# A change to a kernel

A Trainium2 kernel in raw Bass. Each change is traced through the code before it is run; then its result is given, and at the end why.

## The inputs

From the reference program:

~~~python
D_MODEL = 2048
BATCH = 1
SEQ = 256
DEPTH = 1
CHUNK = 64
N_MIXERS = 4
CONV_KERNEL = 31
LN_EPS = 1e-5
RWKV_HEAD_DIM = 64
RWKV_HEADS = D_MODEL // RWKV_HEAD_DIM
DECAY_LORA = 96
AAA_LORA = 96
GATE_LORA = 256
GN_EPS = 64e-5
SHORT_KERNEL = 3
FOX_HEAD_DIM = 128
FOX_HEADS = D_MODEL // FOX_HEAD_DIM
Q_BLOCK = 128
D_FF = 4 * D_MODEL
RMS_EPS = 1e-6
D_MIX = D_MODEL
D_POOL = D_MIX // 2
POOL_WINDOWS = (2, 4, 8, 16)
N_POOL_GROUPS = len(POOL_WINDOWS)
POOL_GROUP = D_POOL // N_POOL_GROUPS
D_ATTN = D_MIX - D_POOL
N_HEADS = 8
HEAD_DIM = D_ATTN // N_HEADS
IDX_HEADS = 16
IDX_DIM = 64
INDEXER_SCALE = (IDX_HEADS * IDX_DIM) ** -0.5
MAX_TOPK = 256
N_BUCKETS = 32
MAX_DISTANCE = 128
PEER_HEADS = 8
PEER_KEYS = 128
N_EXPERTS = PEER_KEYS * PEER_KEYS
PEER_QDIM = 256
PEER_HALF = PEER_QDIM // 2
PEER_TOPK = 16
PEER_CHUNK = 128
ALPHA = (2 * DEPTH) ** 0.25
BETA = (8 * DEPTH) ** -0.25
NEG_INF = -1e30
D_IN = sum(SPLIT_SIZES)
_drawn_inputs = setup_inputs
def setup_inputs(seed=0):
    out = dict(first_inputs(seed))
    for name, value in second_inputs(seed + 1).items():
        if name != "x":
            out[name + "_2"] = value
    return out
def setup_inputs(seed=0):
    import zlib
    import numpy as np
    out = dict(_drawn_inputs(seed))
    spreads = {}
    factors = {'norm1_g': 3.041,
     'cc_b_in': 3.117,
     'cc_ln_g': 2.944,
     'cc_ln_b': 3.298,
     'ln2_b_2': 2.79,
     'norm2_g': 3.358,
     'cc_dw_b': 3.354,
     'cc_b_out': 3.996}
    for name, (base, spread) in spreads.items():
        noise = np.random.default_rng([zlib.crc32(name.encode()), seed]).standard_normal(out[name].shape)
        drawn = base * np.exp(spread * noise) if base else spread * noise
        out[name] = __import__('jax').numpy.asarray(drawn.astype(out[name].dtype))
    for name, factor in factors.items():
        out[name] = (out[name] * factor).astype(out[name].dtype)
    return out
~~~

## The kernel

This version passes the check below. Parts that the changes do not touch are left out, as marked.

~~~python
from contextlib import ExitStack
import concourse.bass as bass
from concourse import mybir
F32 = mybir.dt.float32
F32R = mybir.dt.float32r
U32 = mybir.dt.uint32
ACT = mybir.ActivationFunctionType
ALU = mybir.AluOpType
AX = mybir.AxisListType.X
P = 128
TOK = 256
NT = TOK // P
D = 2048
KT = D // P
D_FF = 4 * D
TAPS = 31
PAD = TAPS - 1
PE_TAPS, LAST_TAPS = 2, 11
CONV_STEPS = 2 * (TAPS - PE_TAPS + 2)
LAST_STEPS = 2 * (TAPS - LAST_TAPS + 1)
LN_EPS, RMS_EPS = 1e-5, 1e-6
ALPHA = 2 ** 0.25
HEADS = 8
IDX_HEADS = 16
IDX_DIM = 64
IDX_SCALE = (IDX_HEADS * IDX_DIM) ** -0.5
TOPK = 64
NEG = -1e30
TAKEN = -3e38
WINDOWS = (2, 4, 8, 16)
BUCKETS = 32
PEER_HEADS = 8
PEER_TOPK = 16
KEYS = 128
SLOTS = PEER_HEADS * PEER_TOPK
RING = 8
DENSE = 1344
CUTS = (0, 512, 1024, DENSE)
PIECES = len(CUTS) - 1
EARLY = CUTS[2]
REST = D - DENSE
V_SLOTS = 5
V_ROWS = 6
G_IN, G_OUT, G_MLP, G_PROJ, G_MIX, G_QRY, G_END = 0, 8, 12, 44, 54, 58, 62
SUBS = 8
PARTS = 4
PART = TOK // 2 // PARTS
HALF = SLOTS // 2
SHARE = HALF // PARTS
PART_ROWS = ("s0 s1 s2 s3 r0 r1 r2 r3 " * 2
             + "s0 s1 s2 s3 x1 x2 r2 r3 " * 2
             + "s0 s1 s2 s3 x1 x2 x3 s0 s1 s2 s3 x1 x2 x3 x4 s0 "
# ... lines 53 to 59 stand in the diff
C_ID, C_ONE, C_IOTA, C_CAUSAL, C_CNT, C_HOT, C_ALPHA, C_END = 0, 128, 256, 384, 896, 1920, 2304, 2432
V_N1, V_N2, V_FIN, V_BV, V_BG, V_DWB, V_LNG, V_LNB, V_BOUT, V_L1G, V_L1B, V_PSC, V_END = (
    0, 16, 32, 48, 64, 80, 96, 112, 128, 144, 160, 176, 184)
PROJ_ORDER = (8, 9, 0, 1, 4, 5, 2, 3, 6, 7)
CHOSEN = ((0, 0, 0), (0, 0, 1), (0, 1), (0, 2), (1, 0, 0), (1, 0, 1), (0, 3), (1, 1), (1, 2), (1, 3))
SCORED = ((0, 0, 0), (1, 0, 0), (0, 0, 1), (1, 0, 1), (0, 1), (1, 1), (0, 2), (1, 2), (0, 3), (1, 3))
def build(nc, a, out):
    with ExitStack() as ctx:
        def sem(name):
            return ctx.enter_context(nc.semaphore(name))
        def at(name, offset, shape, dtype=F32):
            return nc.alloc_sbuf_tensor_at(name, [shape[0], *shape[1:]], dtype, offset=offset)
        KB = 1024
        base = (nc.sbuf_base + 63) // 64 * 64
        o_x, o_t, o_ah, o_al = base, base + 16 * KB, base + 32 * KB, base + 48 * KB
        o_raw, o_hi, o_lo = base + 64 * KB, base + 96 * KB, base + 112 * KB
        o_z = base + 128 * KB
        o_c = o_z + 64 * KB
        X = at("X", o_x, [P, KT, TOK])
        T = at("T", o_t, [P, KT, TOK])
        fold = T[:, KT - 4:KT]
        A = at("A", o_ah, [P, 2, KT, TOK], F32R)
        assert o_al == o_ah + KT * TOK * 4
        A_hi, A_lo = A[:, 0], A[:, 1]
        raw = at("raw", o_raw, [P, 4, 4, 512])
        w_hi = at("w_hi", o_hi, [P, 4, 2, 512], F32R)
        w_lo = at("w_lo", o_lo, [P, 4, 2, 512], F32R)
        cst = at("cst", o_c, [P, C_END])
        o = o_c + C_END * 4
        VT = at("VT", o, [P, V_END]); o += V_END * 4
        dwT = at("dwT", o, [P, KT, 32]); o += KT * 32 * 4
        mean_sb = at("mean_sb", o, [P, TOK]); o += TOK * 4
        root = at("root", o, [P, TOK]); o += TOK * 4
        rstd = at("rstd", o, [P, TOK]); o += TOK * 4
        rb = at("rb", o, [BUCKETS, HEADS]); o += 64
        warm = at("warm", o, [P, 8]); o += 64
        assert o <= nc.sbuf_usable_end, (o, nc.sbuf_usable_end)
        ident = cst[:, C_ID:C_ID + P]
        ones = cst[:, C_ONE:C_ONE + P]
        alpha_id = cst[:, C_ALPHA:C_ALPHA + P]
        xnat = at("xnat", o_z + 16 * KB, [P, NT, D])
        xsc = at("xsc", o_z + 32 * KB, [P, NT, D])
        dwn = at("dwn", o_z + 56 * KB, [P, D // 4])
        vecs = at("vecs", o_al + 8 * KB, [P, 2, P])
        rbB = at("rbB", o_z + 44 * KB, [BUCKETS, HEADS, P])
        xstat = at("xstat", o_al + 13 * KB, [P, NT, 8])
        brow = at("brow", o_z + 32 * KB, [P, HEADS, 384])
        Z = at("Z", o_z, [P, KT, TOK])
        B = at("B", o_z + 16 * KB, [P, 2, KT, TOK], F32R)
        B_hi, B_lo = B[:, 0], B[:, 1]
        upad = at("upad", o_z + 48 * KB, [P, 2, PAD + TOK])
        sig = at("sig", o_z + 51 * KB, [P, 2, TOK])
        diag = at("diag", o_z + 53 * KB, [P, 2, LAST_TAPS, P])
        relu = at("relu", o_z + 48 * KB, [P, 4, TOK])
        sq = at("sq", o_z + 52 * KB, [P, 4, TOK])
        tile_sum = at("tile_sum", o_z + 56 * KB, [P, TOK])
        rstd2 = at("rstd2", o_z + 57 * KB, [P, TOK])
        xsq = at("xsq", o_z + 58 * KB, [P, 4, TOK])
        proj = at("proj", o_z, [P, 40, TOK])
        wt = at("wt", o_z + 48 * KB, [P, KT, IDX_DIM + IDX_HEADS])
        twice = at("twice", o_z + 54 * KB, [IDX_DIM, 2, IDX_DIM])
        kw = at("kw", o_z + 55 * KB, [IDX_DIM + IDX_HEADS, TOK])
        BT = at("BT", o_z + 40 * KB, [P, HEADS, TOK])
        kidx = at("kidx", o_z + 58 * KB, [P, TOK])
        widx = at("widx", o_z + 59 * KB, [P, NT, IDX_HEADS])
        score = at("score", o_z + 59 * KB + 256, [P, TOK])
        work = at("work", o_z + 60 * KB + 256, [P, TOK])
        keep = at("keep", o_z + 61 * KB + 256, [P, NT, TOK])
        top8 = at("top8", o_z + 63 * KB + 256, [P, 8])
        stat = at("stat", o_z + 63 * KB + 512, [P, 2, HEADS])
        shift = at("shift", o_z + 62 * KB, [P, 2, TOK])
        mix_sum = at("mix_sum", o_z + 56 * KB, [P, TOK])
        L = (at("L0", o_z + 32 * KB, [P, HEADS, P]), at("L1", o_z + 48 * KB, [P, HEADS, TOK]))
        pT = (at("pT0", o_z + 36 * KB, [P, HEADS, P]), at("pT1", o_t, [P, 2 * HEADS, P]))
        poolw = at("poolw", o_t, [P, 4, 2, 256])
        pbuf = at("pbuf", o_t + 8 * KB, [P, 2, 2, 16 + TOK])
        vnat = at("vnat", o_t + 8 * KB, [P, NT, HEADS * P])
        qh = at("qh", o_z, [P, KT // 2, TOK])
        wq_spare = (at("wq_t", o_t, [P, 8, 512]), at("wq_z1", o_z + 8 * KB, [P, 4, 512]), at("wq_z2", o_z + 24 * KB, [P, 4, 512]))
        def query_weight(g, k):
# ... lines 140 to 160 left out
        eid = at("eid", o, [P, NT, SLOTS], U32); o += KB
        o_gate = o
        gate = at("gate", o, [P, NT, SLOTS]); o += KB
        dots = at("dots", o, [P, NT, SLOTS]); o += KB
        gelu = at("gelu", o, [P, NT, SLOTS]); o += KB
        coef = at("coef", o, [P, NT, SLOTS]); o += KB
        eijs = at("eijs", o, [P, NT, 2, SLOTS]); o += 2 * KB
# ... lines 168 to 184 left out
        part_coef = at("part_coef", o_z + 16 * KB - 512, [P, SLOTS])
# ... lines 186 to 219 left out
        bank = [psum(f"bank{m}") for m in range(4)]
# ... lines 221 to 231 left out
        consts_in, cst2_in, rows_in = sems("consts_in", "cst2_in", "rows_in")
# ... lines 233 to 252 left out
        subk_in, subT_ps, subT_ok, hn_ps, hn_ok = sems("subk_in", "subT_ps", "subT_ok", "hn_ps", "hn_ok")
# ... lines 254 to 270 left out
        turned_ps, turned_ok, pe_dot_ps, pe_dot_ok = cst2_in, brow_out, rows_in, consts_in
        TURNED_PS, TURNED_OK, PE_DOT_PS, PE_DOT_OK = 16, 16, 32, 16 * 11
        rowT = at("rowT", o_t, [P, 2, D])
        turn_banks = (bank[0], bank[1], bank[3], misc[0])
        def pe_dot(n):
            return (bank[2], misc[1], misc[2], misc[3])[(n - len(PE_ROWS)) % 4][:, 0:P]
# ... lines 277 to 298 left out
        def _(sp):
# ... lines 300 to 360 left out
            sp.wait_ge(row_used, RING + NT * SLOTS)
# ... lines 362 to 375 left out
        def _(pool):
# ... lines 377 to 398 left out
            def gather(table, t, first, n):
                with pool.Fori(0, n // (2 * RING)) as r:
                    for half in range(2):
                        nc.gpsimd.tensor_copy(ering[:, half, :],
                                              eid[:, t, bass.ds((2 * r + half) * RING + first % SLOTS, RING)]
# ... lines 404 to 411 left out
            def shared_rounds(first, n):
                for N in range(first, first + n):
                    nc.gpsimd.tensor_copy(ering[:, N % 2, :], eid[:, 0, N * RING:N * RING + RING]).then_inc(ering_ok, 1)
                    pool.wait_ge(ering_ok, N + 1)
                    for j in range(RING):
                        pool.wait_ge(row_used, N * RING + j + 1)
                        if (N - 1, j) in PE_ROWS:
                            pool.wait_ge(turned_ps, TURNED_PS + 4 * (PE_ROWS.index((N - 1, j)) + 1))
# ... lines 420 to 422 left out
            for t in range(NT):
                pool.wait_ge(bank_done[3], G_END if t else G_QRY)
                for h in range(2):
                    pool.wait_ge(eid_ok, CHOSEN.index((t, 0, h)) + 1)
                    gather(a["peer_u"][0], t, t * SLOTS + h * SLOTS // 8, SLOTS // 8)
                for g in range(1, 2 if t else 4):
# ... lines 429 to 431 left out
                    else:
                        gather(a["peer_u"][0], t, t * SLOTS + g * SLOTS // 4, SLOTS // 4)
            pool.wait_ge(eid_ok, len(CHOSEN) + 1)
            for n, name in enumerate(PART_ROWS):
                N = SLOTS + HALF + n
# ... lines 437 to 446 left out
                pool.wait_ge(row_used, RING + max([N - RING] + [SLOTS + HALF + m for m in before]) + 1)
# ... lines 448 to 458 left out
            def value_experts(Q, half, t):
                nc.gpsimd.tensor_copy(ering[:, half, :], eid[:, t, bass.ds((Q - t * (SLOTS // RING)) * RING, RING)]
                                      ).then_inc(vring_ok, 1)
                pool.wait_ge(vring_ok, Q + 1)
            V_FIRST = NT * SLOTS // RING
            pool.wait_ge(row_used, RING + NT * SLOTS)
            value_experts(0, 0, 0)
            value_rows(V_FIRST, 0, 0, V_ROWS)
            pool.wait_ge(mat_ok, 2 + 2 * SLOTS // 4)
# ... lines 468 to 470 left out
            pairs = SLOTS // RING // 2
# ... lines 472 to 477 left out
        def _(pe):
# ... lines 479 to 761 left out
                    pe.wait_ge(bank_free[3], G_QRY + 2)
                score(misc[t], t, 0, 2)
            def second_head():
                pe.wait_ge(bank_free[0], G_QRY + 2)
                pe.wait_ge(bank_free[1], G_QRY + 2)
                pe.wait_ge(hn_ok, 4)
                for t in range(NT):
                    score(misc[2 + t], t, 2, 2)
            def key_scores(g):
                def work():
                    pe.wait_ge(bank_free[3], G_QRY + g + 2)
                    pe.wait_ge(hn_ok, 4)
                    if g != 2:
                        pe.wait_ge(key_ok, SCORED.index((1, g - 2) if g == 3 else (1, 0, 1)) + 1)
                    for t in range(NT):
                        score(misc[2 * (g % 2) + t], t, 4 * g, 4)
                return work
            def head_0_queries(t):
                banks = (bank[0], bank[1]) if t == 0 else (bank[2], bank[3])
                for m in range(2):
                    pe.wait_ge(bank_free[2 * t + m], G_QRY + 1)
                for k in range(KT):
                    if t and k == 4:
                        first_head(0)
                    pe.wait_ge(n_out["ln1"], k + 1)
                    pe.wait_ge(raw_in[k // 4], (G_QRY + 9) * 16)
                    for m in range(2):
                        last = nc.tensor.matmul(banks[m][:, 0:P], raw[:, k // 4, k % 4, m * P:(m + 1) * P],
                                                X[:, k, t * P:(t + 1) * P], start=(k == 0), stop=(k == KT - 1))
                        if k == KT - 1:
                            last.then_inc(bank_done[2 + m] if t else fq_ps, 1)
            def head_1_queries(m):
                pe.wait_ge(fq_ok, FQ_OK + m + 1)
                for k in range(KT):
                    last = nc.tensor.matmul(bank[m][:, 0:TOK], raw[:, k // 4, k % 4, (2 + m) * P:(3 + m) * P], X[:, k, :],
                                            start=(k == 0), stop=(k == KT - 1))
                    if m == 1 and k % 2 and k < KT - 1:
                        last.then_inc(sub_used, 1)
                last.then_inc(bank_done[m], 1)
            def queries(g, hooks):
                for s in range(SUBS):
                    if s in hooks:
                        hooks[s]()
                    if g % 2 == 0:
                        pe.wait_ge(raw_in[s // 2], (G_QRY + 10) * 16)
                    elif s == 0:
                        pe.wait_ge(wq_t_in, 16 + 16 * (g // 2 + 1))
                    elif s == 4:
                        pe.wait_ge(wq_z_in, 64 + 32 * (g // 2 + 1))
                    for m in range(4):
                        if s == 0:
                            pe.wait_ge(bank_free[m], G_QRY + g + 1)
                        for k in range(2):
                            kt = 2 * s + k
                            last = nc.tensor.matmul(bank[m][:, 0:TOK],
                                                    query_weight(g, kt)[:, m * P:(m + 1) * P],
                                                    X[:, kt, :], start=(kt == 0), stop=(kt == KT - 1))
                        if s == SUBS - 1:
                            last.then_inc(bank_done[m], 1)
            subkeys_turned()
            head_0_queries(0)
            head_0_queries(1)
            first_head(1)
            head_1_queries(0)
            pe.wait_ge(key_ok, SCORED.index((1, 0, 0)) + 1)
            tokens_turned(0)
            head_1_queries(1)
            second_head()
            queries(1, {})
            for g in range(2, 4):
                queries(g, {2: key_scores(g - 1)})
            key_scores(3)()
            tokens_turned(4)
            pe.sem_inc(quad_ps, 2)
            pe.sem_inc(piece_used, 2 * PIECES)
            def turn_keys(t):
                pe.wait_ge(eid_ok, CHOSEN.index((t, 3)) + 1)
                for k in range(2):
                    last = nc.tensor.transpose(misc[t][:, k * P:(k + 1) * P], eijs[:, t, k, :], ident)
                last.then_inc(keyT_ps, 1)
# ... lines 842 to 848 stand in the diff
                    last = nc.tensor.matmul(acc[t][c][:, 0:CUTS[c + 1] - CUTS[c]], alpha_id,
                                            hnat[:, t, CUTS[c]:CUTS[c + 1]], start=True, stop=False)
                last.then_inc(alpha_ps, 1)
            def part_tokens(q):
                for c in range(4):
                    pe.wait_ge(hn_ok, 9 + max(4 * q + c - 1, 0))
                    nc.tensor.matmul((bank[2], misc[1])[c % 2][:], pick[:, q, :], hnat[:, 1, 512 * c:512 * c + 512],
                                     start=True, stop=True).then_inc(hn_ps, 1)
            def to_parts(src, at_col, n):
                pe.wait_ge(half_ok, n)
                for q in range(PARTS):
                    last = nc.tensor.matmul(bank[3][:, at_col + q * HALF:at_col + (q + 1) * HALF], pick[:, q, :], src,
                                            start=True, stop=True)
                last.then_inc(half_ps, 1)
            def part_weights(q):
                pe.wait_ge(coef_ok, 3 + q)
                pe.wait_ge(mat_ok, 2 + min(TOK // 2 // 4 + q * PART // 4, EARLY_STEPS + 1))
                nc.tensor.matmul(misc[2][:, 0:PART], coef[:, 1, :], ident[:, q * PART:(q + 1) * PART], start=True, stop=False)
                nc.tensor.matmul(misc[2][:, 0:PART], part_coef[:], stack[:], start=False, stop=True).then_inc(coefT_ps, 1)
            def quads(first, rounds):
                with pe.Fori(first, first + rounds) as r:
                    for h in range(2):
                        q = 2 * r + h
                        if 2 * first < EARLY_STEPS:
                            pe.wait_ge(oh_ok, 13 * q + 13)
                        else:
                            pe.wait_ge(oh_ok, 5 * q + (8 * EARLY_STEPS + 5))
                        pe.wait_ge(mat_ok, q + 1)
                        for i in range(4):
                            last = nc.tensor.matmul(misc[2 + h][:, i * P:(i + 1) * P], hot[:, h, 1, i, :],
                                                    hot[:, h, 0, i, :], start=True, stop=True)
                        last.then_inc(quad_ps, 1)
            def row_turned(n):
                r, j = PE_ROWS[n]
                pe.wait_ge(row_in[j], 16 * r + 16)
                for c in range(4):
                    if n:
                        pe.wait_ge(turned_ok, TURNED_OK + 4 * (n - 1) + c + 1)
                    for i in range(4):
                        d = slice((4 * c + i) * P, (4 * c + i + 1) * P)
                        last = nc.tensor.transpose(turn_banks[c][:, i * P:(i + 1) * P], row(0, j)[:, d], ident)
                    last.then_inc(turned_ps, 1)
            def row_dots(n):
                if n >= 4:
                    r, j = PE_ROWS[n - 4]
                    pe.wait_ge(row_used, RING + (r + 1) * RING + j + 1)
                for k in range(KT):
                    if k % 4 == 0:
                        pe.wait_ge(turned_ok, TURNED_OK + 4 * n + k // 4 + 1)
                    last = nc.tensor.matmul(pe_dot(n), rowT[:, n % 2, k * P:(k + 1) * P], X[:, k, 0:P],
                                            start=(k == 0), stop=(k == KT - 1))
                last.then_inc(pe_dot_ps, 1)
            for m in range(4):
                pe.wait_ge(bank_free[m], G_END + 1)
            pe.wait_ge(hn_ok, 8)
            for n, (r, j) in enumerate(PE_ROWS):
                row_turned(n)
                row_dots(n)
            pe.wait_ge(turned_ok, TURNED_OK + 4 * len(PE_ROWS))
            turn_keys(0)
            pe.wait_ge(row_used, RING + (SLOTS // RING - 1) * RING)
            part_tokens(0)
            pe.wait_ge(key_neg_ok, 1)
            alpha_tokens(0)
            turn_weights()
            quads(0, 8)
            to_parts(eid_half[:], 0, 1)
            quads(8, 8)
            to_parts(gate[:, 1, HALF:SLOTS], 256, 2)
            pe.wait_ge(hn_ok, 13)
            turn_keys(1)
            pe.wait_ge(keyT_ok, 1)
            part_tokens(1)
            for q in range(2):
                part_weights(q)
                part_tokens(2 + q)
                if q:
                    pe.wait_ge(half_ok, 3)
                    pe.wait_ge(hn_ok, 9 + 4 * PARTS)
                    alpha_tokens(1)
# ... lines 929 to 935 left out
            pe.wait_ge(mat_ok, 2 + 2 * SLOTS // 4)
# ... lines 937 to 958 left out
        def _(act):
# ... lines 960 to 1277 left out
            for g in range(1, 4):
                if g > 1:
                    group_scores(g - 1)
                for m in range(4):
                    query_out(g, m)
            group_scores(3)
            tokens_out(4)
            def hot_quad(t, r, h):
                q, first = 2 * r + (h + 32 * t), 8 * r + 4 * h
                act.wait_ge(quad_ps, q + 1)
                act.sem_inc(passed, 1)
                for k in range(2):
                    for i in range(4):
                        nc.scalar.activation(hot[:, h, k, i, :], cst[:, C_IOTA:C_IOTA + KEYS], ACT.Abs,
                                             bias=neg_key[:, k, bass.ds(first + i, 1)]).then_inc(oh_ok, 1)
                act.wait_ge(oh_ok, 13 * q + 8)
                act.sem_inc(passed, 1)
                nc.scalar.activation(hot[:, h], hot[:, h], ACT.Relu, bias=cst[:, C_IOTA + 1:C_IOTA + 2], scale=-2.0
                                     ).then_inc(oh_ok, 1)
                act.wait_ge(oh_ok, 13 * q + 9)
                act.sem_inc(passed, 1)
                for i in range(4):
                    nc.scalar.activation(hot[:, h, 0, i, :], hot[:, h, 0, i, :], ACT.Copy,
                                         scale=coefT[:, t, bass.ds(first + i, 1)]).then_inc(oh_ok, 1)
            def weights_out(t, q, r, h):
                act.wait_ge(quad_ps, 2 * r + (h + 8 * q + 32 * t + 3))
                act.sem_inc(passed, 1)
                nc.scalar.copy(wmat[:, t * PARTS + q, :, bass.ds(8 * r + 4 * h, 4)].rearrange("p i n -> p n i"),
                               misc[2 + h][:].rearrange("p (n i) -> p n i", n=4)).then_inc(mat_ok, 1)
            def part_quads(t, q, more):
                with act.Fori(0, 4 if more else 3) as r:
                    for h in range(2):
                        weights_out(t, q, r, h)
                        hot_quad(t, r + (4 * q + 1), h)
                if not more:
                    for h in range(2):
                        weights_out(t, q, 3, h)
            def weigh(t, first, end):
                act.wait_ge(row_used, RING + SLOTS * t + end)
                nc.scalar.activation(gelu[:, t, first:end], dots[:, t, first:end], ACT.Gelu).then_inc(gelu_ok, 1)
            def part_gelu(q):
                weigh(1, HALF + q * SHARE, HALF + (q + 1) * SHARE)
            def part_coefT(q):
                act.wait_ge(coefT_ps, 2 + q)
                nc.scalar.copy(coefT[:, 1, q * PART:(q + 1) * PART], misc[2][:, 0:PART]).then_inc(coefT_ok, 1)
            def part_tokens_out(q):
                for c in range(4):
                    act.wait_ge(hn_ps, 8 + 4 * q + c + 1)
                    nc.scalar.copy(hpart[q % 2][:, 512 * c:512 * c + 512], (bank[2], misc[1])[c % 2][:]).then_inc(hn_ok, 1)
            def keys_out(t):
                act.wait_ge(keyT_ps, t + 1)
                nc.scalar.mul(neg_key[:], misc[t][:, 0:2 * P].rearrange("p (s n) -> p s n", s=2), -1.0).then_inc(key_neg_ok, 1)
                if t:
                    nc.scalar.copy(keyT[:], misc[t][:, 0:2 * P].rearrange("p (s n) -> p s n", s=2)).then_inc(keyT_ok, 1)
                act.wait_ge(key_neg_ok, t + 1)
            def soft(t):
                act.wait_ge(gcen_ok, t + 1)
                nc.scalar.activation(gate[:, t, :], gate[:, t, :], ACT.Exp).then_inc(gexp_ok, 1)
            def value_high(i, cols):
                if cols.start == 0:
                    act.wait_ge(v_in[i % V_SLOTS], 16 * (i // V_SLOTS) + 32)
                    act.wait_ge(piece_used, PIECES * i + 2)
                nc.scalar.copy(v_hi[i % 2][:, cols], v_raw[:, i % V_SLOTS, cols]).then_inc(vhi_ok, 1)
            def weights_high(i):
                act.wait_ge(piece_used, PIECES * i + 3)
                nc.scalar.copy(g_hi[:, i % 2].rearrange("p t (q n) -> p (t q) n", q=PARTS), wmat[:, :, i, :]).then_inc(ghi_ok, 1)
            def row_turned_out(n):
                if n >= 2:
                    act.wait_ge(pe_dot_ps, PE_DOT_PS + n - 1)
                for c in range(4):
                    act.wait_ge(turned_ps, TURNED_PS + 4 * n + c + 1)
                    nc.scalar.copy(rowT[:, n % 2, 512 * c:512 * c + 512], turn_banks[c][:]).then_inc(turned_ok, 1)
            for n, (r, j) in enumerate(PE_ROWS):
                if (r, j) == (SOFT_AT, 3):
                    act.wait_ge(eid_ok, CHOSEN.index((0, 3)) + 1)
                    nc.scalar.copy(pick[:].rearrange("p q (b n) -> p q b n", b=PARTS),
                                   ident.rearrange("p (q n) -> p q n", q=PARTS)
                                   .unsqueeze(2).broadcast_to([P, PARTS, PARTS, PART])).then_inc(hn_ok, 1)
                    soft(0)
                    load_table(ACT.Gelu, 6)
# ... lines 1358 to 1364 stand in the diff
            act.sem_inc(mat_ok, 2)
            act.wait_ge(coefT_ok, 1)
            for h in range(2):
                hot_quad(0, 0, h)
            for q in range(3):
                part_quads(0, q, True)
            soft(1)
            load_table(ACT.Gelu, 4)
            part_quads(0, 3, False)
            keys_out(1)
            weigh(1, 0, HALF)
            act.wait_ge(eid_ok, len(CHOSEN))
            part_tokens_out(1)
            for q in range(2):
                part_gelu(q)
                part_coefT(q)
                part_tokens_out(2 + q)
                act.wait_ge(coefT_ok, 2 + q)
                for h in range(2):
                    hot_quad(1, 4 * q, h)
                part_quads(1, q, False)
            part_gelu(2)
            early, late = slice(0, EARLY), slice(EARLY, DENSE)
            act.wait_ge(row_used, RING + last_use("x2") + 1)
            value_high(0, early)
            value_high(0, late)
            part_coefT(2)
            part_gelu(3)
            for h in range(2):
                weights_out(1, 2, 0, h)
            part_coefT(3)
            for q in range(2, 4):
                with act.Fori(1 if q == 2 else 0, 4) as r:
                    for h in range(2):
                        weights_out(1, q, r, h)
            act.wait_ge(mat_ok, 2 + 2 * SLOTS // 4)
            weights_high(0)
            for i in range(1, 4):
                value_high(i, early)
                weights_high(i)
                value_high(i, late)
            act.wait_ge(coefT_ps, 2 + PARTS)
            nc.scalar.copy(coef[:, 1, :], misc[3][:, 0:P]).then_inc(coefT_ok, 1)
            for i in range(4, KEYS):
                value_high(i, early)
                weights_high(i)
                value_high(i, late)
            load_table(ACT.Sqrt, 5)
            for t in range(NT):
                act.wait_ge(var_ok, t + 1)
                nc.scalar.activation(fstat[:, t, 3:4], fstat[:, t, 2:3], ACT.Sqrt).then_inc(rt_ok, 1)
        @block.vector
        def _(dve):
            step = Steps(dve, dve_step)
            V = nc.vector
            def over_tiles(tile, n):
                return tile.unsqueeze(1).broadcast_to([P, n, tile.shape[1]])
            def normalise(n, src, sums, pair, scaled, low):
                def less_rest(c):
                    first, end = CHUNKS[c]
                    tiles = src[:, first:end, :]
                    step(V.tensor_tensor(tiles, tiles, over_tiles(pair[:, 0, :], end - first), ALU.add))
                dve.wait_ge(n_meansb[n], 3)
                less_rest(0)
                dve.wait_ge(n_var[n], 1)
                V.scalar_tensor_tensor(rstd[:], sums[:, 0:TOK], LN_EPS, pair[:, 1, :], ALU.add, ALU.subtract
                                       ).then_inc(n_eps[n], 1)
                less_rest(1)
                dve.wait_ge(n_root[n], 1)
                step(V.reciprocal(rstd[:], root[:]))
                scaled(0)
                scaled(1)
                for c in range(2, len(CHUNKS)):
                    less_rest(c)
                    low(c - 2)
                    scaled(c)
                for c in range(len(CHUNKS) - 2, len(CHUNKS)):
                    low(c)
            def reciprocal_root(n, ps, eps, done):
                dve.wait_ge(done, 1)
# ... lines 1445 to 1764 left out
            def heads_of(g, head):
                return (1, 2 * g + sum(head)) if head else (2, 2 * g)
# ... lines 1767 to 1819 left out
            rounds = SLOTS // RING
            def pe_row_dot(n, done):
                r, j = PE_ROWS[n]
# ... lines 1823 to 1826 left out
            def expert_dots(t, first, n, j_first=0, j_end=RING):
                for r in range(first, first + n):
                    N = r + t * rounds
                    for j in range(j_first, j_end):
                        if t == 0 and (r - 1, j) in PE_ROWS:
                            pe_row_dot(PE_ROWS.index((r - 1, j)), (row_used, 1) if (r, j) in PE_ROWS else (pe_dot_ok, 1))
                        elif t == 0 and (r, j) in PE_ROWS:
                            dve.wait_ge(row_used, RING + r * RING + j)
                            dve.sem_inc(row_used, 1)
                        if t == 0 and (r, j) in PE_ROWS:
# ... lines 1837 to 1843 left out
            def part_dots(q, first, n):
                dve.wait_ge(hn_ok, 9 + 4 * (q + 1))
                for i in range(q * SHARE + first, q * SHARE + first + n):
                    N = SLOTS + HALF + i
# ... lines 1848 to 1851 left out
            def membership():
                step(V.tensor_reduce(member[:], ident.rearrange("p (b n) -> p b n", b=PARTS), AX, ALU.add), hold=False)
                step(V.tensor_reduce(stack[:], ident.rearrange("p (b n) -> p n b", b=PARTS), AX, ALU.add), hold=False)
                step(V.memset(coef[:, 1, HALF:SLOTS], 0.0), hold=False)
                step(V.memset(part_coef[:], 0.0))
                V.tensor_scalar(rest[:], hnat[:, :, DENSE:D], ALPHA, None, ALU.mult).then_inc(rest_ok, 1)
            def experts_to_parts():
                step(V.scalar_tensor_tensor(eid_half[:], eijs[:, 1, 0, HALF:SLOTS], float(KEYS), eijs[:, 1, 1, HALF:SLOTS],
# ... lines 1860 to 1889 left out
            def part_coefficients(q):
# ... lines 1891 to 1893 left out
                V.tensor_tensor(part_coef[:, HALF:SLOTS].rearrange("p (b s) -> p b s", b=PARTS), part_gate[:, q],
# ... lines 1895 to 1904 left out
            def gathered(n):
                j, N, t = n % RING, NT * rounds + n // RING, n // SLOTS
                dve.wait_ge(row_in[j], 16 * N + 16)
                dve.wait_ge(row_used, N * RING + (RING + j))
                V.scalar_tensor_tensor(rest[:, t, :], vrow[j], coef[:, t, n % SLOTS:n % SLOTS + 1],
# ... lines 1910 to 1931 left out
            coefficients(0, SLOTS)
# ... lines 1933 to 2001 left out
            dve.wait_ge(row_used, (NT + 2) * (SLOTS // RING) * RING + RING)
# ... lines 2003 to 2051 left out
~~~

## The check

Each version is built for the chip and then run in the instruction-level simulator with its race detector on. The run must end, and the outputs must be finite and agree with the reference within bounds. A version can fail by a data race, a semaphore race, a deadlock, NaN or inf, wrong values, a read of memory that it has not written, or a refusal by the build. The simulator fills memory that was never written with NaN and refuses most reads of bytes that still belong to an earlier tile. The race detector takes semaphore waits and drains, with what follows from them, as order. Queue order serves between TensorE's matmuls and transposes, except in the row-tile case below; on another engine it does not order a compute instruction's write after an earlier compute instruction's read, whatever the distance. It also counts as data races, when nothing orders them, two engines on one PSUM bank and 32-partition quadrant, reads included; two matmuls from different row tiles of one tiling mode into one bank and quadrant; and two Pool instructions in which different Q7 cores both read or both write the same 16 partitions, the cores being counted from each operand's start partition. A wait on an engine's compute instruction covers its earlier compute instructions. Most reads of SBUF or PSUM bytes last written under another tensor's name are refused, padding included.

## Change 1, to the kernel above

~~~diff
--- before.py
+++ after.py
@@ -53,7 +53,8 @@
              + "s1 s2 s3 x1 x2 x3 x4 s0 s1 s2 s3 x1 x3 x4 s0 s1").split()
 EARLY_STEPS = TOK // 2 // 4 + 2 * PART // 4
 SOFT_AT = 10
-PE_ROWS = [(r, j) for r in range(4, SLOTS // RING - 1) for j in (3, 5, 7) if (r, j) != (4, 3) and (j != 5 or r in (6, 8, 10, 12))]
+PE_ROWS = [(r, j) for r in range(4, SLOTS // RING - 1) for j in (3, 5, 7) if (r, j) not in ((4, 3), (4, 5))]
+PE_LATE = sum((r + 1, j) not in PE_ROWS for r, j in PE_ROWS)
 SHIFT_TILES = 12
 TO_MEAN = -KT / SHIFT_TILES
 CHUNKS = ((0, 2), (2, 4), (4, 8), (8, 12), (12, 16))
@@ -842,7 +843,7 @@
             acc = ((bank[0], bank[1], misc[0]), (bank[2], bank[3], misc[1]))
             def turn_weights():
                 pe.wait_ge(coef_ok, 1)
-                pe.wait_ge(pe_dot_ok, PE_DOT_OK + 2)
+                pe.wait_ge(pe_dot_ok, PE_DOT_OK + PE_LATE)
                 nc.tensor.transpose(misc[2][:, 0:P], coef[:, 0, :], ident).then_inc(coefT_ps, 1)
             def alpha_tokens(t):
                 for c in range(PIECES):
@@ -1358,7 +1359,7 @@
                 row_turned_out(n)
             keys_out(0)
             part_tokens_out(0)
-            act.wait_ge(pe_dot_ok, PE_DOT_OK + 2)
+            act.wait_ge(pe_dot_ok, PE_DOT_OK + PE_LATE)
             weigh(0, 0, SLOTS)
             act.wait_ge(coefT_ps, 1)
             nc.scalar.copy(coefT[:, 0, :], misc[2][:, 0:P]).then_inc(coefT_ok, 1)
~~~

### Trace

1. The hunks, in order.
 - `PE_ROWS` gains the (r, 5) rows with r odd or 14, and `PE_LATE` is new. This touches the order `n`, `rowT`, the PSUM banks of `pe_dot(n)`, and the counts on `turned_ps`, `turned_ok`, `pe_dot_ps`, `pe_dot_ok` and `row_used`.
 - `turn_weights` on PE waits for `PE_DOT_OK + PE_LATE` instead of `+ 2`, before writing misc[2].
 - ACT takes the same new wait before `weigh(0, 0, SLOTS)`.

2. Lists. SLOTS = 128, so r runs 4..14.
 - Before: 33 - 1 - 7 = 25 rows, ending (13,3) (13,7) (14,3) (14,7) at n = 21..24.
 - After: 33 - 2 = 31 rows. n = 0 is (4,7); then each of r = 5..14 gives 3, 5, 7. Hence (13,7) is n = 27, and (14,3), (14,5), (14,7) are n = 28, 29, 30.

3. `PE_LATE`: does the new wait ever get its count? (r + 1, j) is absent from the list only for r = 14, so it is 3. In round 15, `expert_dots` passes `(pe_dot_ok, 1)` for j = 3, 5, 7, which makes three increments. The old list made six (four at j = 5), which explains why a literal 2 was no exact total there. The new value is reachable and is the last one.

4. Can the denser list deadlock? `row_dots(n)` waits for the consumption of n - 4.
 - First such trip, n = 4 = (6,3): n - 4 = (4,7), so `row_used` 8 + 40 + 8 = 56, reached in round 5 at j = 7.
 - Middle, (9,5): n - 4 = (8,3), consumed in round 9 at j = 3. That needs only earlier dots and rows (9,0..2).
 - Last, n = 30: n - 4 = 26 = (13,5), consumed in round 14 at j = 5.
 DVE there needs dot 26, which PE issued before. The pool's `turned_ps` wait for (N - 1, j) is met by transposes whose preceding `row_dots` wait on earlier DVE positions. No cycle shows in the printed lines. (10,3) is still in the list, so ACT's `SOFT_AT` branch still runs.

5. Chain start at (5,5): (4,5) is absent, so DVE takes the `elif`, with `dve.sem_inc(row_used, 1)`, as it did for (6,5). The count stays one per slot.

6. First banks of `pe_dot`: (0 - 31) % 4 = 1, so n = 0 writes misc[1], where before it was misc[3]. Is it free? PE waits for `hn_ok` 8, which `tokens_out(4)` raises on ACT after `group_scores(3)`, and for every `bank_free`. The body of `group_scores` is left out; the printed order on ACT supports the reuse.

7. Last banks, counted from the end: n = 27 is bank[2], 28 misc[1], 29 misc[2], 30 misc[3]. Before, bank[2] and misc[1] held (13,3) and (13,7), both read by DVE in round 14. Now misc[1] holds (14,3), which `pe_row_dot` consumes in round 15 at j = 3.

8. Who writes misc[1] next? After the row loop: `turn_keys(0)` (misc[0]), then `pe.wait_ge(row_used, RING + (SLOTS // RING - 1) * RING)`, then `part_tokens(0)`, whose c = 1 matmul goes to `misc[1][:]`, all 512 columns. The wait value is 8 + 120 = 128, reached when round 14, j = 7 is counted. DVE has then still to do round 15, j = 0, 1, 2 before it reads misc[1].

9. Does another wait close it?
 - `hn_ok` for c = 1 is 9, raised by ACT's `pick` copy around (10,3).
 - `turned_ok` is ACT's count and covers copies out of `turn_banks`, not DVE's read.
 - `eid_ok` index (0,3) is for a choice that feeds rounds 12 to 15, so it precedes them.
 - `row_dots(30)` only waited for round 14, j = 5.
 - The `pe_dot_ok` wait of 3 would cover the read, but it stands in `turn_weights`, after `part_tokens(0)` and `alpha_tokens(0)`. Even `key_neg_ok` comes after the matmul.
 So nothing orders DVE's read of dot 28 before PE's write to misc[1]. bank[2] for c = 0 holds (13,7), consumed in round 14, and is covered.

10. Consequence. The Trainium skill's PSUM page says a TensorE write and a VectorE read in one bank and quadrant at once collide, with no arbitration in hardware. The detector counts the unordered pair, whatever the timing. Wrong dots could also follow if the write lands first, but the race is present on every schedule. The body of `pe_row_dot` is left out; its name, `pe_dot(n)` and the n - 4 guard place the read there. Forecast: a data race on misc[1] between `part_tokens(0)` and DVE's round 15 read.

Verdict before the run: it fails with a data race (chance of passing: 5 in 100).

### Result

The version failed with a data race.

~~~text
PsumBankConflict: PSUM bank conflict (core 0): DVE READ(misc1) and the earlier PE WRITE(misc1) both use PSUM bank 5, partitions 0-31, and nothing orders them: the earlier instruction is PE instruction #10226 and engine DVE is only synchronized with PE instructions through #10158.
Prior Instruction I-8801 :  PE Matmult wait:S[hn_ok]>=9 out=[dt.float32@misc1_set:[[512, 128], [1, 512]]] in=[dt.float32@hnat_105_set+2560:[[4096, 128], [1, 512]], dt.float32@pick_131_set:[[512, 128], [1, 128]]] start_tensor_calc=True stop_tensor_calc=True tile_size=(128, 128) tile_position=(0, 0)  update:S[hn_ps]++1
Current Instruction I-19771 : DVE TENSOR_TENSOR_REDUCE wait:S[rows_in]>=61 out=[dt.float32@misc1_set:[[512, 128], [1, 128]], dt.float32@dots_123_set+115:[[256, 128], [1, 1]]] in=[dt.float32@misc1_set:[[512, 128], [1, 128]], dt.float32@cst_55_set:[[2432, 128], [1, 128]], 0, 1] isa_opcode=174 verify=True op_name=TENSOR_TENSOR_REDUCE rd1_en=True subdim=0 shape=CustomDveShape.TTSS imm2=0.0 row=1 perf_max=0 stateful=False 
~~~

## Trying a fix

Steps 8 and 9 found it. DVE's `S[rows_in]>=61` is 32 + 28 + 1, so dot 28; `dots` column 115 is (14,3). PE's `hn_ok>=9` matmul on misc1 is `part_tokens(0)`, c = 1. It needs DVE's first late `pe_dot_ok` increment beforehand.

~~~diff
--- before.py
+++ after.py
@@ -909,4 +909,5 @@
             turn_keys(0)
             pe.wait_ge(row_used, RING + (SLOTS // RING - 1) * RING)
+            pe.wait_ge(pe_dot_ok, PE_DOT_OK + 1)
             part_tokens(0)
             pe.wait_ge(key_neg_ok, 1)
~~~

The first late increment marks DVE's read of dot 28, so misc[1] is free when `part_tokens(0)` writes it. bank[2] stays covered by `row_used` 128, and dots 29 and 30 by the `PE_LATE` wait in `turn_weights`. Round 15 needs only transposes and dots already issued, so a deadlock is unlikely unless a left-out DVE line waits on later PE work. The partial count is safe, since later increments follow on DVE. A hidden second fault is the main risk. Chance of passing: 85 in 100.

The patched version passed the check.

The run confirms that the added wait orders DVE's read of dot 28 before `part_tokens(0)`, and that the partial count and 31 rows pass; the patched version was not run on a chip. It cures the fault and keeps the change. It orders slightly more than the fault needs: c = 0, on bank[2], waits too. The body of `pe_row_dot`, which raises `pe_dot_ok`, is left out; the pass bears out that the increment comes with the read or after it. "Round 15 needs only transposes and dots already issued" is too narrow: `shared_rounds` must also gather its rows.

## Why change 1 failed

The rule is that of the check and of the Trainium skill's PSUM page: a TensorE write and a VectorE read in one bank and quadrant need an order between them. Before the change, the last four entries put (13,7) in `misc[1]` and (13,3) in `bank[2]`. Both were consumed in round 14, so the gate of 128 covered them. The added (14,5) moved (14,3), which is read in round 15, into `misc[1]`. On a chip, an overlap would collide, unarbitrated, and an earlier write would replace the dot.

The trace in hindsight. Steps 7 to 9 decided it: bank by count from the list's end, then the gate of 128 against a read in round 15. Step 10 inferred the read's place from the name of `pe_row_dot`, whose body is left out, from `pe_dot(n)` and from the n - 4 guard; the message confirms it. Steps 4 and 6 rest partly on left-out bodies. The patched version keeps all 31 entries and starts at `misc[1]`, so its pass bears out both the early reuse in step 6 and the absence of a deadlock in step 4. No second fault showed.

To carry over. When a change adds or removes entries of a list whose positions also pick PSUM banks, work out which entry now sits in each bank that is reused next, and compare the place of its last read with the wait before the reuse.
